# A change to a kernel

A Trainium2 kernel in Tile for eight cores. Each change is traced through the code before it is run; then its result is given, and at the end why.

## The inputs

From the reference program:

~~~python
D_MODEL = 1024
BATCH = 1
SEQ = 128
DEPTH = 2
DEC_BATCH = 1
DEC_SEQ = 512
PAST_LEN = 128
GRID_W = 64
D_A = D_MODEL
FOURIER_GROUPS = 4
FOURIER_GROUP_DIM = D_A // FOURIER_GROUPS
D_B = D_MODEL
CONV_K = 3
FC_IN = 2 * D_A + 4 * D_B
SSD_EXPAND = 2
SSD_D_INNER = SSD_EXPAND * D_MODEL
SSD_HEAD_DIM = 64
SSD_HEADS = SSD_D_INNER // SSD_HEAD_DIM
SSD_GROUPS = 8
SSD_D_STATE = 128
SSD_CONV_DIM = SSD_D_INNER + 2 * SSD_GROUPS * SSD_D_STATE
SSD_IN = SSD_D_INNER + SSD_CONV_DIM + 2 * SSD_HEADS
CHUNK = 128
EPS = 1e-6
kernel_name = "hybrid_fourier_shortconv_ssd_diffusion_step"
_drawn_inputs = setup_float32
def setup_float32(seed: int = 0) -> dict:
    key = jax.random.key(0)
    ks = jax.random.split(key, 24)
    nrm = lambda k, shape, s: jax.random.normal(k, shape, jnp.float32) * s
    ne = (DEPTH + 1) // 2
    no = DEPTH // 2
    dt0 = jnp.exp(jax.random.uniform(ks[14], (no, 2, SSD_HEADS), jnp.float32,
                                     minval=math.log(1e-3), maxval=math.log(1e-1)))
    return {
        "x_prompt": nrm(ks[0], (BATCH, SEQ, D_MODEL), 1.0),
        "x_sample": nrm(ks[1], (DEC_BATCH, DEC_SEQ, D_MODEL), 1.0),
        "state_ssm": nrm(ks[2], (DEC_BATCH, no, 2, SSD_HEADS, SSD_HEAD_DIM, SSD_D_STATE), 0.3),
        "c": nrm(ks[3], (DEC_BATCH, D_MODEL), 1.0),
        "c_ctx": nrm(ks[4], (D_MODEL,), 1.0),
        "w_mod": nrm(ks[5], (DEPTH, D_MODEL, 3 * D_MODEL), D_MODEL ** -0.5),
        "b_mod": nrm(ks[6], (DEPTH, 3 * D_MODEL), 0.02),
        "norm_g": 1.0 + nrm(ks[7], (DEPTH, D_MODEL), 0.02),
        "fc_w_in": nrm(ks[8], (ne, D_MODEL, FC_IN), D_MODEL ** -0.5),
        "fc_conv_w": nrm(ks[9], (ne, CONV_K, D_B), CONV_K ** -0.5),
        "fc_w_out": nrm(ks[10], (ne, D_A + D_B, D_MODEL), (D_A + D_B) ** -0.5),
        "ssd_w_in": nrm(ks[11], (no, D_MODEL, SSD_IN), D_MODEL ** -0.5),
        "ssd_conv_w": nrm(ks[12], (no, CONV_K, SSD_CONV_DIM), CONV_K ** -0.5),
        "ssd_conv_b": nrm(ks[13], (no, SSD_CONV_DIM), 0.02),
        "ssd_dt_bias": dt0 + jnp.log(-jnp.expm1(-dt0)),
        "ssd_a_log": jnp.log(jax.random.uniform(ks[15], (no, 2, SSD_HEADS), jnp.float32, minval=1.0, maxval=16.0)),
        "ssd_d": 1.0 + nrm(ks[16], (no, SSD_HEADS), 0.1),
        "ssd_norm_g": 1.0 + nrm(ks[17], (no, SSD_D_INNER), 0.02),
        "ssd_w_out": nrm(ks[18], (no, SSD_D_INNER, D_MODEL), SSD_D_INNER ** -0.5),
        "final_norm_g": 1.0 + nrm(ks[19], (D_MODEL,), 0.02),
    }
def setup_float32(seed=0):
    import zlib
    import numpy as np
    out = dict(_drawn_inputs(seed))
    spreads = {}
    factors = {'ssd_d': 4.353, 'ssd_norm_g': 6.856, 'final_norm_g': 2.801}
    for name, (base, spread) in spreads.items():
        noise = np.random.default_rng([zlib.crc32(name.encode()), seed]).standard_normal(out[name].shape)
        drawn = base * np.exp(spread * noise) if base else spread * noise
        out[name] = jnp.asarray(drawn.astype(out[name].dtype))
    for name, factor in factors.items():
        out[name] = (out[name] * factor).astype(out[name].dtype)
    return out
def setup_inputs():
    return {k: jnp.asarray(v).astype(jnp.bfloat16) for k, v in setup_float32(0).items()}
~~~

## The kernel

This version passes the check below.

~~~python
import numpy as np
import ml_dtypes
import concourse.bass as bass
from concourse import mybir
BF = mybir.dt.bfloat16
F32 = mybir.dt.float32
ACT = mybir.ActivationFunctionType
ALU = mybir.AluOpType
EPS = 1e-6
GROUPS = [list(range(8))]
def input_shard_spec():
    return {
        "w_mod": (None, None, ("core_a", "core_b", "hbm")),
        "b_mod": (None, ("core_a", "core_b", "hbm")),
    }
TAGS = {
    "fap0": "hea", "fap1": "heb", "fap2": "w_x", "fap3": "w_z", "sta": "dbig", "fab0": "hmS", "fab1": "dbig", "faa0": "wm0", "faa1": "wm1", "buf_s": "w_u",
    "M0": "w_za", "M1": "w_c", "M2": "w_v", "M3": "w_b", "M4": "w_zb",
    "xbcs": "xTa0", "hin": "xTa1", "szs": "zts", "yUs": "yTs", "xd0": "szas", "xd1": "szbs", "xd2": "cSs", "xd3": "bSs",
    "hep": "xTp", "fop": "xr",
    **{f"{n}{l}{g}": f"{n}{g}" for n in ("send", "recv") for l in range(2) for g in "abp"},
}
def _bf(a):
    return np.ascontiguousarray(np.asarray(a, np.float64).astype(np.float32).astype(ml_dtypes.bfloat16))
def _tables():
    i = np.arange(128)
    ident = np.eye(128)
    upper = (i[:, None] <= i[None, :]).astype(np.float64)
    lower = (i[:, None] >= i[None, :]).astype(np.float64)
    s_lt_j = (i[None, :] < i[:, None]).astype(np.float64)
    j_lt_s = (i[:, None] < i[None, :]).astype(np.float64)
    masks = np.stack([ident, upper, lower, s_lt_j, j_lt_s, np.ones((128, 128))], axis=1)
    def dft(n):
        m = np.arange(n)
        ang = 2 * np.pi * ((m[:, None] * m[None, :]) % n) / n
        return np.cos(ang), np.sin(ang)
    c, s = dft(512)
    sc = 1.0 / np.sqrt(512 * 256)
    big = np.stack([c * sc, -s * sc], axis=1)
    c, s = dft(128)
    sc = 1.0 / np.sqrt(128 * 256)
    small = np.stack([c * sc, -s * sc], axis=1)
    c, s = dft(256)
    halves = np.stack(
        [np.concatenate([c[:, h * 128:(h + 1) * 128], s[:, h * 128:(h + 1) * 128]], axis=1) for h in range(2)]
    )
    return _bf(masks), _bf(big), _bf(small), _bf(halves)
class _Ordered:
    def __init__(self, tc, engine):
        self.tc, self.engine = tc, engine
    def __getattr__(self, name):
        def call(*args, **kwargs):
            return self.tc.keep_in_program_order(getattr(self.engine, name)(*args, **kwargs))
        return call
def kernel(tc, ins, outs):
    nc = tc.nc
    G = nc.gpsimd
    V, S, T = [_Ordered(tc, e) for e in (nc.vector, nc.scalar, nc.tensor)]
    t_masks, t_big, t_small, t_halves = _tables()
    d_masks = nc.inline_tensor(t_masks, name="tmasks")
    d_big = nc.inline_tensor(t_big, name="tdftbig")
    d_small = nc.inline_tensor(t_small, name="tdftsmall")
    d_halves = nc.inline_tensor(t_halves, name="tdfthalves")
    pid = nc.sync.partition_id()
    with tc.sbuf_pool(name="sb", bufs=1) as P, tc.tile_pool(name="ps", bufs=1, space=bass.MemoryType.PSUM) as PS:
        def sb(shape, dt, name):
            return P.tile(shape, dt, name=name, tag=TAGS.get(name, name))
        def ps(shape, dt=F32, name="acc", tag="s"):
            return PS.tile(shape, dt, name=name, tag=tag, bufs={"s": 6, "p": 2}[tag])
        def load(dst, src):
            return nc.sync.dma_start(out=dst, in_=src)
        def dep(a, b, sync):
            cls = mybir.DependencyClass.Sync if sync else mybir.DependencyClass.NoSync
            tc.add_manual_dep(a.ins, b.ins.name, mybir.DependencyInfo(cls, mybir.DependencyReason.DATA), reason="order")
        def bcast_send(dsts, srcs, stream, **pat):
            with tc.collective(replica_groups=GROUPS, shared_outs=[d[:] for d in dsts], sems=len(dsts), stream=stream) as cc:
                for i, (d, s_) in enumerate(zip(dsts, srcs)):
                    cc.remote_dma_broadcast_einops(d[:], s_[:], remote_sem=cc.sems[i], **pat)
                sent = next(i for i in reversed(nc.cur_bb.bb.instructions) if i.engine == mybir.EngineType.Pool)
                for i, d in enumerate(dsts):
                    cc.wait_inc(cc.sems[i], 16, acquire=[d[:]])
            return sent
        xo = sb([80, 1024], BF, "xo")
        xs_own = ins["x_sample"][0].rearrange("(f r t) d -> f r t d", f=2, t=32)
        for f in range(2):
            load(xo[32 * f:32 * f + 32], xs_own[f, bass.ds(pid, 1)].rearrange("r t d -> (r t) d"))
        load(xo[64:80], ins["x_prompt"][0][bass.ds(pid * 16, 16), :])
        masks = sb([128, 6, 128], BF, "masks")
        load(masks[:, 0], d_masks[:, 0, :])
        cond = sb([128, 2, 8], BF, "cond")
        load(cond[:, 0], ins["c"][0].rearrange("(p k) -> p k", k=8))
        load(cond[:, 1], ins["c_ctx"][:].rearrange("(p k) -> p k", k=8))
        wm = [sb([128, 8, 384], BF, f"wm{l}") for l in range(2)]
        wmv = ins["w_mod"][0].rearrange("(p k) n -> p k n", k=8)
        load(wm[0][:, 0:4], wmv[:, 0:4])
        load(wm[0][:, 4:8], wmv[:, 4:8])
        bm = sb([1, 2, 384], BF, "bm")
        load(bm[:], ins["b_mod"][:, :].unsqueeze(0))
        ng = sb([128, 2, 8], BF, "ng")
        load(ng[:, 0], ins["norm_g"][0].rearrange("(k p) -> p k", p=128))
        ident, m_up, m_lo, m_sj, m_js, m_one = [masks[:, i, :] for i in range(6)]
        fcw = ins["fc_w_in"][0].rearrange("(k p) n -> p k n", p=128)
        w_u = sb([128, 8, 256], BF, "w_u")
        load(w_u[:], fcw[:, :, bass.ds((pid // 2) * 256, 256)])
        S.preload_act_table(ACT.Silu)
        epsb = sb([128, 1], F32, "epsb")
        V.memset(epsb[:], EPS)
        neghalf = sb([128, 2], F32, "neghalf")
        V.memset(neghalf[:], -0.5)
        one2 = sb([1, 2], BF, "one2")
        V.memset(one2[:], 1.0)
        cvs = sb([128, 8, 66], BF, "cvs")
        cvp = sb([128, 130], BF, "cvp")
        V.memset(cvs[:], 0.0)
        V.memset(cvp[:], 0.0)
        ssq = sb([80, 2], F32, "ssq")
        rr = sb([80, 1], F32, "rr")
        junk = sb([80, 512], BF, "junk")
        junk2 = sb([80, 512], BF, "junk2")
        xr = sb([80, 1024], BF, "xr")
        S.activation(junk[:], xo[:, 0:512], ACT.Square, accum_out=ssq[:, 0:1])
        V.tensor_tensor_reduce(junk2[:], xo[:, 512:1024], xo[:, 512:1024], 1.0, 0.0, ALU.mult, ALU.add, ssq[:, 1:2])
        V.tensor_tensor(rr[:], ssq[:, 0:1], ssq[:, 1:2], ALU.add)
        V.tensor_scalar(rr[:], rr[:], 1.0 / 1024, EPS, ALU.mult, ALU.add)
        G.tensor_tensor(rr[:], rr[:], neghalf[0:80, 0:1], ALU.pow)
        condf = sb([128, 8, 2], BF, "condf")
        S.activation(condf[:], cond[:].rearrange("p c k -> p k c"), ACT.Silu)
        nT = [sb([128, 4, 64], BF, f"nT{h}") for h in range(2)]
        nP = sb([128, 8, 16], BF, "nP")
        for h in range(2):
            V.tensor_scalar_mul(xr[:, h * 512:(h + 1) * 512], xo[:, h * 512:(h + 1) * 512], rr[:, 0:1])
        for h in range(2):
            tp = ps([128, 4, 80], BF, name="tp")
            for k in range(4):
                T.transpose(tp[:, k], xr[:, (4 * h + k) * 128:(4 * h + k + 1) * 128], ident[0:80, 0:80])
            V.tensor_copy(nT[h][:], tp[:, :, 0:64])
            S.activation(nP[:, 4 * h:4 * h + 4], tp[:, :, 64:80], ACT.Copy)
        def mod_half(l, tag):
            mine = sb([128, 3, 2], F32, f"modmine{l}")
            acc = ps([128, 3, 2], name="modps", tag=tag)
            for j in range(3):
                for k in range(8):
                    T.matmul(acc[:, j], wm[l][:, k, j * 128:(j + 1) * 128], condf[:, k, :], start=(k == 0), stop=False)
                T.matmul(acc[:, j], bm[:, l, j * 128:(j + 1) * 128], one2[:], start=False, stop=True)
            g = V.tensor_copy(mine[:], acc[:])
            return mine, sb([128, 8, 3, 2], F32, f"modall{l}"), g
        def mod_finish(l, every):
            flat = every[:].rearrange("p r j c -> p (r j) c")
            amod = sb([128, 8, 2], F32, f"amod{l}")
            V.scalar_tensor_tensor(amod[:], flat[:, 8:16, :], 1.0, ng[:, l].unsqueeze(2).to_broadcast([128, 8, 2]), ALU.add, ALU.mult)
            return flat, amod
        mine0, every0, gate0 = mod_half(0, "s")
        xTa = [sb([128, 8, 4, 64], BF, f"xTa{h}") for h in range(2)]
        xTp = sb([128, 8, 8, 16], BF, "xTp")
        with tc.collective(replica_groups=GROUPS, shared_outs=[xTa[0][:], xTa[1][:], xTp[:], every0[:]], sems=4) as cc:
            cc.remote_dma_broadcast_einops(xTa[0][:], nT[0][:], remote_sem=cc.sems[0], repeat="R p k t -> S p R k t")
            cc.remote_dma_broadcast_einops(every0[:], mine0[:], remote_sem=cc.sems[3], repeat="R p j c -> S p R j c")
            cc.remote_dma_broadcast_einops(xTa[1][:], nT[1][:], remote_sem=cc.sems[1], repeat="R p k t -> S p R k t")
            cc.remote_dma_broadcast_einops(xTp[:], nP[:], remote_sem=cc.sems[2], repeat="R p k t -> S p R k t")
            for i, d in enumerate((xTa[0], xTa[1], xTp, every0)):
                cc.wait_inc(cc.sems[i], 16, acquire=[d[:]])
        mod0, amod0 = mod_finish(0, every0)
        def late(dst, src):
            i = load(dst, src)
            dep(i, gate0, True)
            return i
        w_sec = {}
        def load_sec(i, nm):
            w_sec[nm] = sb([128, 8, 128], BF, "w_" + nm)
            late(w_sec[nm][:], fcw[:, :, bass.ds(pid * 128 + 1024 * i, 128)])
        load_sec(1, "za")
        load_sec(3, "c")
        load_sec(4, "v")
        dftc = sb([128, 2, 256], BF, "dftc")
        late(dftc[:], d_halves[:, :, :].rearrange("h (k p) n -> p h k n", p=128)[:, bass.ds(pid % 2, 1)].rearrange("p h k n -> p (h k) n"))
        load_sec(2, "b")
        fcv = sb([128, 3], BF, "fcv")
        late(fcv[:], ins["fc_conv_w"][0].rearrange("t c -> c t")[bass.ds(pid * 128, 128), :])
        load_sec(5, "zb")
        late(masks[:, 1:6], d_masks[:, 1:6, :])
        dbig = sb([128, 4, 2, 512], BF, "dbig")
        late(dbig[:], d_big[:, :, :].rearrange("(m p) c l -> p m c l", p=128))
        wo = sb([128, 2, 1024], BF, "wo")
        for i in range(2):
            late(wo[:, i], ins["fc_w_out"][0][bass.ds(pid * 128 + 1024 * i, 128), :])
        dsmall = sb([128, 2, 128], BF, "dsmall")
        late(dsmall[:], d_small[:, :, :])
        late(wm[1][:], ins["w_mod"][1].rearrange("(p k) n -> p k n", k=8))
        late(ng[:, 1], ins["norm_g"][1].rearrange("(k p) -> p k", p=128))
        sw = ins["ssd_w_in"][0].rearrange("(k p) n -> p k n", p=128)
        w_B = sb([128, 8, 128], BF, "w_B")
        w_C = sb([128, 8, 128], BF, "w_C")
        w_x = sb([128, 8, 256], BF, "w_x")
        w_z = sb([128, 8, 256], BF, "w_z")
        late(w_B[:], sw[:, :, bass.ds(pid * 128 + 4096, 128)])
        late(w_C[:], sw[:, :, bass.ds(pid * 128 + 5120, 128)])
        late(w_x[:], sw[:, :, bass.ds(pid * 256 + 2048, 256)])
        w_dt = sb([128, 8, 2, 4], BF, "w_dt")
        for d in range(2):
            late(w_dt[:, :, d], sw[:, :, bass.ds(pid * 4 + 6144 + 32 * d, 4)])
        h0 = sb([128, 2, 2, 128], BF, "h0")
        for d in range(2):
            late(h0[:, d], ins["state_ssm"][0, 0, d].rearrange("h p n -> (h p) n")[bass.ds(pid * 256, 256), :].rearrange("(j q) n -> q j n", q=128))
        dtb = sb([128, 2, 4], BF, "dtb")
        alog = sb([128, 2, 4], BF, "alog")
        cvw = sb([128, 4, 3], BF, "cvw")
        cvb = sb([128, 4], BF, "cvb")
        dsk = sb([128, 2], BF, "dsk")
        sng = sb([128, 2], BF, "sng")
        gfT = sb([128, 8], BF, "gfT")
        cw_v = ins["ssd_conv_w"][0].rearrange("t c -> c t")
        cb_v = ins["ssd_conv_b"][0].unsqueeze(1)
        for i, off in enumerate([(256, 0), (256, 128), (128, 2048), (128, 3072)]):
            late(cvw[:, i], cw_v[bass.ds(pid * off[0] + off[1], 128), :])
            late(cvb[:, i:i + 1], cb_v[bass.ds(pid * off[0] + off[1], 128), :])
        late(dtb[:], ins["ssd_dt_bias"][0][:, bass.ds(pid * 4, 4)].partition_broadcast(128))
        late(alog[:], ins["ssd_a_log"][0][:, bass.ds(pid * 4, 4)].partition_broadcast(128))
        for hh in range(2):
            for j in range(2):
                late(dsk[hh * 64:(hh + 1) * 64, j:j + 1], ins["ssd_d"][0, :][bass.ds(pid * 4 + 2 * j + hh, 1)].partition_broadcast(64))
        late(sng[:], ins["ssd_norm_g"][0][bass.ds(pid * 256, 256)].rearrange("(j p) -> p j", p=128))
        late(gfT[:], ins["final_norm_g"][:].rearrange("(k p) -> p k", p=128))
        wo2 = sb([128, 2, 1024], BF, "wo2")
        class Stream:
            def __init__(self, nm):
                self.nm, self.s = nm, nm == "s"
                self.n, self.c = (512, 0) if self.s else (128, 1)
                self.nt = self.n // 128
        class Group:
            def __init__(self, nm, st, lo, w, col, c):
                self.nm, self.st, self.lo, self.w, self.col, self.c = nm, st, lo, w, col, c
                self.n = 8 * w
        SS, PP = Stream("s"), Stream("p")
        GA, GB, GP = Group("a", SS, 0, 32, 0, 0), Group("b", SS, 256, 32, 32, 0), Group("p", PP, 0, 16, 64, 1)
        GROUPS3 = (GA, GB, GP)
        SS.hm = sb([128, 8, 512], BF, "hmS")
        PP.hm = sb([128, 8, 128], BF, "hmP")
        for k in range(8):
            src = xTa[k // 4][:, :, k % 4, :].rearrange("p r (f t) -> p f r t", f=2)
            dst = SS.hm[:, k].rearrange("p (f r t) -> p f r t", f=2, t=32)
            if k % 3 != 2:
                V.tensor_scalar(dst, src, amod0[:, k, 0:1], mod0[:, k, 0:1], ALU.mult, ALU.add)
            else:
                S.activation(dst, src, ACT.Identity, scale=amod0[:, k, 0:1], bias=mod0[:, k, 0:1])
        hv = PP.hm[:].rearrange("p k (r t) -> p r k t", t=16)
        for r in range(0, 8, 4):
            for op, m in ((ALU.mult, amod0[:, :, 1:2]), (ALU.add, mod0[:, 0:8, 1:2])):
                G.tensor_tensor(hv[:, r:r + 4], xTp[:, r:r + 4] if op == ALU.mult else hv[:, r:r + 4], m.unsqueeze(1).to_broadcast([128, 4, 8, 16]), op)
        class Layer0:
            def __init__(self, st):
                self.st, self.n, self.tag, nm = st, st.n, st.nm, st.nm
                n = st.n
                self.uT = sb([128, 2, n], BF, "uT" + nm)
                self.sza = sb([128, n], BF, "sza" + nm)
                self.szb = sb([128, n], BF, "szb" + nm)
                self.cS = sb([128, n], BF, "cS" + nm)
                self.bS = sb([128, n], BF, "bS" + nm)
                self.zt = sb([128, st.nt, 256], BF, "zt" + nm)
                st.yT = sb([128, 2, n], BF, "yT" + nm)
            def acc(self):
                return ps([128, self.n])
            def mm(self, w, lo, acc, ks=range(8)):
                for k in ks:
                    T.matmul(acc[:], w[:, k, lo:lo + 128], self.st.hm[:, k], start=(k == 0), stop=(k == 7))
            def u(self):
                accs = [self.acc() for _ in range(2)]
                for k in range(8):
                    for i in range(2):
                        self.mm(w_u, 128 * i, accs[i], [k])
                V.tensor_copy(self.uT[:, 0], accs[0][:])
                S.activation(self.uT[:, 1], accs[1][:], ACT.Copy)
            def sec(self, nm):
                a = self.acc()
                self.mm(w_sec[nm], 0, a)
                if nm == "za":
                    S.activation(self.sza[:], a[:], ACT.Silu)
                elif nm == "zb":
                    S.activation(self.szb[:], a[:], ACT.Silu)
                elif nm == "c":
                    S.activation(self.cS[:], a[:], ACT.Copy)
                elif nm == "b":
                    S.activation(self.bS[:], a[:], ACT.Copy)
                elif self.st.s:
                    V.tensor_tensor(cvs[:, :, 1:65], a[:].rearrange("p (r w) -> p r w", w=64), self.cS[:].rearrange("p (r w) -> p r w", w=64), ALU.mult)
                else:
                    V.tensor_tensor(cvp[:, 1:129], a[:], self.cS[:], ALU.mult)
            def gate_b(self):
                V.tensor_tensor(self.bS[:], self.bS[:], self.szb[:], ALU.mult)
            def z(self):
                for t in range(self.st.nt):
                    zp = ps([128, 256])
                    for i in range(2):
                        T.matmul(zp[:], self.uT[:, i, t * 128:(t + 1) * 128], dftc[:, i, :], start=(i == 0), stop=(i == 1))
                    if t % 2:
                        S.activation(self.zt[:, t], zp[:], ACT.Copy)
                    else:
                        V.tensor_copy(self.zt[:, t], zp[:])
            def conv(self):
                cp = self.acc()
                for i in range(3):
                    if self.st.s:
                        T.matmul(cp[:].rearrange("p (r w) -> p r w", w=64), fdiag[:, i], cvs[:, :, i:i + 64], start=(i == 0), stop=(i == 2))
                    else:
                        T.matmul(cp[:], fdiag[:, i], cvp[:, i:i + 128], start=(i == 0), stop=(i == 2))
                V.tensor_tensor(self.st.yT[:, 1], cp[:], self.bS[:], ALU.mult)
            def y(self):
                yp = self.acc()
                for m in range(self.st.nt):
                    for c in range(2):
                        rhs = dbig[:, m, c, :] if self.st.s else dsmall[:, c, :]
                        T.matmul(yp[:], self.zt[:, m, c * 128:(c + 1) * 128], rhs, start=(m == 0 and c == 0), stop=(m == self.st.nt - 1 and c == 1))
                return V.tensor_tensor(self.st.yT[:, 0], yp[:], self.sza[:], ALU.mult)
        L0 = Layer0(SS)
        L0.u()
        L0.sec("za")
        L0.sec("c")
        fdiag = sb([128, 3, 128], BF, "fdiag")
        L0.sec("v")
        L0.z()
        L0.sec("b")
        for i in range(3):
            V.tensor_scalar_mul(fdiag[:, i], ident, fcv[:, i:i + 1])
        L0.sec("zb")
        L0.gate_b()
        xoT = sb([128, 8, 80], BF, "xoT")
        tp = ps([128, 8, 80], BF, name="tp", tag="p")
        for k in range(8):
            T.transpose(tp[:, k], xo[:, k * 128:(k + 1) * 128], ident[0:80, 0:80])
        V.tensor_copy(xoT[:], tp[:])
        L0.conv()
        gate1 = L0.y()
        mine1, every1, _ = mod_half(1, "p")
        bcast_send([every1], [mine1], "m1", repeat="R p j c -> S p R j c")
        def out_proj(g, w, mod, lay):
            st, c, wd = g.st, g.c, g.w
            send = sb([128, 8, 8, wd], BF, f"send{lay}{g.nm}")
            g.recv = sb([128, 8, 8, wd], BF, f"recv{lay}{g.nm}")
            for k in range(8):
                a = ps([128, g.n], tag="s")
                for i in (1, 0):
                    T.matmul(a[:], w[:, i, k * 128:(k + 1) * 128], st.yT[:, i, g.lo:g.lo + g.n], start=(i == 1), stop=(i == 0))
                dst = send[:, :, k, :]
                av = a[:].rearrange("p (s t) -> p s t", t=wd)
                if k % 2 == 0:
                    g.last = V.tensor_scalar_mul(dst, av, mod[:, 16 + k, c:c + 1])
                else:
                    S.activation(dst, av, ACT.Copy, scale=mod[:, 16 + k, c:c + 1])
            g.sent = bcast_send([g.recv], [send], f"x{g.nm}", rearrange="R p S k t -> S p R k t")
        def reduce(g, extra):
            banks = []
            for h in range(2):
                a = ps([128, 4, g.w], name="red", tag="s")
                T.matmul(a[:], ident, extra[:, 4 * h:4 * h + 4], start=True, stop=False)
                for r in range(8):
                    T.matmul(a[:], ident, g.recv[:, r, 4 * h:4 * h + 4], start=False, stop=(r == 7))
                banks.append(a)
            return banks
        out_proj(GA, wo, mod0, 0)
        out_proj(GB, wo, mod0, 0)
        def late2(dst, src, after):
            dep(load(dst, src), after, True)
        late2(w_z[:], sw[:, :, bass.ds(pid * 256, 256)], GB.last)
        def mid_reduce(g):
            nm, wd = g.nm, g.w
            g.x1 = sb([128, 8, wd], BF, "x1" + nm)
            sq = sb([128, 8, wd], BF, "sq" + nm)
            g.xa = sb([128, 8, wd], BF, "xa" + nm)
            g.red = reduce(g, xoT[:, :, g.col:g.col + wd])
            g.ssp = ps([128, wd], name="ssp", tag="p")
            for h in (0, 1):
                S.activation(sq[:, 4 * h:4 * h + 4], g.red[h][:], ACT.Square)
                V.tensor_tensor(g.xa[:, 4 - 4 * h:8 - 4 * h], g.red[1 - h][:], abc[g.c][:, 4 - 4 * h:8 - 4 * h], ALU.mult)
            g.ssq = sq
        def mid_norm(g):
            nm, wd = g.nm, g.w
            for k in range(8):
                T.matmul(g.ssp[:], m_one, g.ssq[:, k], start=(k == 0), stop=(k == 7))
            lnr = sb([128, wd], F32, "lnr" + nm)
            r1 = sb([128, wd], BF, "r1" + nm)
            S.activation(lnr[:], g.ssp[:], ACT.Ln, scale=1.0 / 1024, bias=epsb[:])
            S.activation(r1[:], lnr[:], ACT.Exp, scale=-0.5)
            hh = sb([128, 8, wd], BF, "hh" + nm)
            V.tensor_tensor(hh[:], g.xa[:], r1[:].unsqueeze(1).to_broadcast([128, 8, wd]), ALU.mult)
            V.tensor_tensor(hh[:], hh[:], sbc[g.c][:], ALU.add)
            g.he = sb([128, 8, 8, wd], BF, "he" + nm)
            bcast_send([g.he], [hh], "y" + nm, repeat="R p k t -> S p R k t")
            g.hl = sb([128, 8, g.n], BF, "hl" + nm)
        def mid_keep(g):
            for h in range(2):
                S.activation(g.x1[:, 4 * h:4 * h + 4], g.red[h][:], ACT.Copy)
        def to_hl(g):
            for q in range(2):
                V.tensor_copy(g.hl[:, 4 * q:4 * q + 4].rearrange("p k (r t) -> p r k t", t=g.w), g.he[:, :, 4 * q:4 * q + 4, :])
        mf = sb([128, 3, 128], F32, "mf")
        cdiag = sb([128, 4, 3, 128], BF, "cdiag")
        ddiag = sb([128, 2, 128], BF, "ddiag")
        hin = sb([128, 4, 2, 256], BF, "hin")
        nega = sb([128, 8], F32, "nega")
        LP = Layer0(PP)
        LP.sec("za")
        LP.sec("zb")
        S.preload_act_table_set("natural_log_exp_and_others")
        LP.u()
        mod1, amod1 = mod_finish(1, every1)
        abc = {0: sb([128, 8, 32], BF, "abc0"), 1: sb([128, 8, 16], BF, "abc1")}
        sbc = {0: sb([128, 8, 32], BF, "sbc0"), 1: sb([128, 8, 16], BF, "sbc1")}
        for c, wd in ((0, 32), (1, 16)):
            V.tensor_copy(abc[c][:], amod1[:, :, c:c + 1].to_broadcast([128, 8, wd]))
            V.tensor_copy(sbc[c][:], mod1[:, 0:8, c:c + 1].to_broadcast([128, 8, wd]))
        mid_reduce(GA)
        LP.sec("c")
        mid_norm(GA)
        LP.sec("v")
        mid_keep(GA)
        mid_reduce(GB)
        LP.z()
        mid_norm(GB)
        LP.sec("b")
        LP.gate_b()
        LP.conv()
        mid_keep(GB)
        LP.y()
        out_proj(GP, wo, mod0, 0)
        late2(wo2[:], ins["ssd_w_out"][0][bass.ds(pid * 256, 256), :].rearrange("(j p) n -> p j n", p=128), GP.last)
        tp = ps([128, 2, 2, 128], BF, name="tp", tag="p")
        for d in range(2):
            for j in range(2):
                T.transpose(tp[:, d, j], h0[:, d, j], ident)
        S.activation(hin[:, 0, 0], tp[:, 0].rearrange("p j n -> p (j n)"), ACT.Copy)
        S.activation(hin[:, 3, 1], tp[:, 1].rearrange("p j n -> p (j n)"), ACT.Copy)
        for st in (SS, PP):
            st.buf = sb([128, 4, st.n + 2], BF, "buf_" + st.nm)
            st.xbc = sb([128, 4, st.n], BF, "xbc" + st.nm)
            st.sz = sb([128, st.nt, 256], BF, "sz" + st.nm)
            st.yT = sb([128, 2, st.n], BF, "yU" + st.nm)
        def constants():
            for i in range(4):
                for tap in range(3):
                    V.tensor_scalar_mul(cdiag[:, i, tap], ident, cvw[:, i, tap:tap + 1])
            V.tensor_copy(mf[:, 0:2], masks[:, 1:3])
            V.tensor_copy(mf[:, 2], m_one)
            for st in (SS, PP):
                V.memset(st.buf[:, :, 0:1], 0.0)
                V.memset(st.buf[:, :, st.n + 1:st.n + 2], 0.0)
            S.activation(nega[:], alog[:].rearrange("p d h -> p (d h)"), ACT.Exp)
        SECW = ((w_x, 0), (w_x, 128), (w_B, 0), (w_C, 0))
        SEQ = (2, 3, 0, 1)
        def proj1(g, i, acc, base):
            w, lo = SECW[i]
            o = acc[:, base:base + g.n]
            for k in range(8):
                if g.st.s:
                    T.matmul(o.rearrange("p (r t) -> p r t", t=g.w), w[:, k, lo:lo + 128], g.he[:, :, k, :], start=(k == 0), stop=(k == 7))
                else:
                    T.matmul(o, w[:, k, lo:lo + 128], g.hl[:, k], start=(k == 0), stop=(k == 7))
        def to_buf(g, i, acc, base, eng):
            dst, src = g.st.buf[:, i, 1 + g.lo:1 + g.lo + g.n], acc[:, base:base + g.n]
            if eng == "v":
                V.tensor_copy(dst, src)
            else:
                S.activation(dst, src, ACT.Copy)
        C40 = [128, 5, 8]
        dtv, dt, aa, dta, dte = [sb(C40, F32, n) for n in ("dtv", "dt", "aa", "dta", "dte")]
        dteb, dtbf = sb(C40, BF, "dteb"), sb(C40, BF, "dtbf")
        ecb = sb([128, 2, 5, 8], BF, "ecb")
        cums = sb([128, 2, 5, 8], F32, "cums")
        ecum = sb([128, 2, 5, 8], F32, "ecum")
        dtbb = dtb[:].rearrange("p d h -> p (d h)")
        gexp = {}
        for g in GROUPS3:
            g.t0, g.nt = (g.lo // 128 if g.st.s else 4), g.n // 128
        def dt_mm(g):
            for t in range(g.nt):
                for k in range(8):
                    T.matmul(dtp[:, g.t0 + t], g.hl[:, k, t * 128:(t + 1) * 128], w_dt[:, k].rearrange("p d h -> p (d h)"), start=(k == 0), stop=(k == 7))
        def dt_chain():
            V.tensor_tensor(dtv[:], dtp[:], dtbb.unsqueeze(1).to_broadcast(C40), ALU.add)
            V.scalar_tensor_tensor(dta[:], dtv[:], -1.0, dtv[:], ALU.mult, ALU.max)
            S.activation(dta[:], dta[:], ACT.Exp, scale=-1.0)
            S.activation(dta[:], dta[:], ACT.Ln, bias=1.0)
            V.scalar_tensor_tensor(dt[:], dtv[:], 0.0, dta[:], ALU.max, ALU.add)
            V.scalar_tensor_tensor(aa[:], dt[:], -1.0, nega[:].unsqueeze(1).to_broadcast(C40), ALU.mult, ALU.mult)
        def decay_mats(t):
            ra = [P.tile([128, 4, 128], BF, name=f"ra{d}{t}", tag=f"ra{d}", bufs=2) for d in range(2)]
            for h in (2, 3):
                G.tensor_tensor(ra[1][:, h], m_lo, aa[:, t, 4 + h:5 + h].to_broadcast([128, 128]), ALU.mult)
            S.activation(ra[1][:, 1], m_lo, ACT.Copy, scale=aa[:, t, 5:6])
            for h in range(4):
                V.tensor_scalar_mul(ra[0][:, h], m_up, aa[:, t, h:h + 1])
            V.tensor_scalar_mul(ra[1][:, 0], m_lo, aa[:, t, 4:5])
            return ra
        def seg(t, ra):
            sg = ps([128, 4, 128], name="sg", tag="p")
            for d in range(2):
                T.matmul(sg[:], (m_sj, m_js)[d], ra[d][:], start=(d == 0), stop=(d == 1))
            gexp[t] = sb([128, 4, 128], BF, f"ge{t}")
            S.activation(gexp[t][:], sg[:], ACT.Exp)
        def cum_mm():
            cum = ps([128, 2, 5, 8], name="cum", tag="p")
            T.matmul(cum[:, 0, :, 0:4], mf[:, 0], aa[:, :, 0:4], start=True, stop=True)
            T.matmul(cum[:, 0, :, 4:8], mf[:, 1], aa[:, :, 4:8], start=True, stop=True)
            T.matmul(cum[:, 1], mf[:, 2], aa[:], start=True, stop=True)
            return cum
        def cum_exp(cum):
            V.tensor_copy(cums[:], cum[:])
            S.activation(ecum[:], cums[:], ACT.Exp)
            V.tensor_tensor(dte[:], cums[:, 1], cums[:, 0], ALU.subtract)
            S.activation(dte[:], dte[:], ACT.Exp)
            V.tensor_tensor(dteb[:], dte[:], dt[:], ALU.mult)
            V.tensor_copy(dtbf[:], dt[:])
            V.tensor_copy(ecb[:], ecum[:])
        held = {}
        def conv_silu(st, i):
            S.activation(st.xbc[:, i], held[i][:], ACT.Silu, bias=cvb[:, i:i + 1])
        def conv1(st, i, hold=False):
            a = held[i] = ps([128, st.n], tag="s")
            for tap in range(3):
                T.matmul(a[:], cdiag[:, i, tap], st.buf[:, i, tap:tap + st.n], start=(tap == 0), stop=(tap == 2))
            if not hold:
                conv_silu(st, i)
        def zproj(g, t):
            a = ps([128, 256], tag="p")
            for k in range(8):
                T.matmul(a[:], g.hl[:, k, t * 128:(t + 1) * 128], w_z[:, k], start=(k == 0), stop=(k == 7))
            S.activation(g.st.sz[:, g.lo // 128 + t], a[:], ACT.Silu)
        accs = {i: ps([128, 512], tag="s") for i in SEQ[:3]}
        to_hl(GA)
        proj1(GA, 2, accs[2], 0)
        constants()
        proj1(GA, 3, accs[3], 0)
        mid_reduce(GP)
        proj1(GA, 0, accs[0], 0)
        mid_norm(GP)
        mid_keep(GP)
        dtp = ps([128, 5, 8], name="dtp", tag="p")
        dt_mm(GA)
        to_hl(GB)
        proj1(GB, 2, accs[2], 256)
        to_buf(GA, 2, accs[2], 0, "s")
        dt_mm(GB)
        to_buf(GB, 2, accs[2], 256, "s")
        to_hl(GP)
        accs[1] = ps([128, 512], tag="s")
        proj1(GB, 3, accs[3], 256)
        to_buf(GA, 3, accs[3], 0, "s")
        dt_mm(GP)
        dt_chain()
        to_buf(GB, 3, accs[3], 256, "s")
        ra = {0: decay_mats(0)}
        proj1(GB, 0, accs[0], 256)
        ra[1] = decay_mats(1)
        conv1(SS, 2, hold=True)
        seg(0, ra[0])
        cum = cum_mm()
        proj1(GA, 1, accs[1], 0)
        seg(1, ra[1])
        ra[2] = decay_mats(2)
        to_buf(GA, 0, accs[0], 0, "v")
        to_buf(GB, 0, accs[0], 256, "s")
        proj1(GB, 1, accs[1], 256)
        cum_exp(cum)
        seg(2, ra[2])
        ra[3] = decay_mats(3)
        conv1(SS, 3, hold=True)
        seg(3, ra[3])
        ra[4] = decay_mats(4)
        to_buf(GA, 1, accs[1], 0, "v")
        to_buf(GB, 1, accs[1], 256, "v")
        paccs = {}
        for i in SEQ:
            if i == 1:
                seg(4, ra[4])
                conv_silu(SS, 2)
                conv_silu(SS, 3)
            paccs[i] = ps([128, 128], tag="s")
            proj1(GP, i, paccs[i], 0)
            to_buf(GP, i, paccs[i], 0, "v")
        for i in SEQ[2:]:
            conv1(SS, i)
        for j in range(2):
            V.tensor_scalar_mul(ddiag[:, j], ident, dsk[:, j:j + 1])
        for j in range(2):
            G.tensor_tensor(wo2[:, j], wo2[:, j], sng[:, j:j + 1].to_broadcast([128, 1024]), ALU.mult)
        xdt, xet, xbt, Mt, sts = {}, {}, {}, {}, {}
        def chunk(g, t):
            st, tc_ = g.st, g.t0 + t
            tok = slice(g.lo + t * 128, g.lo + (t + 1) * 128)
            tp = ps([128, 3, 128], BF, name="tp", tag="s")
            for i in range(3):
                T.transpose(tp[:, i], st.xbc[:, i, tok], ident)
            cb = ps([128, 128], name="cb", tag="s")
            T.matmul(cb[:], st.xbc[:, 2, tok], st.xbc[:, 3, tok], start=True, stop=True)
            xb = xbt[tc_] = sb([128, 3, 128], BF, f"xb{tc_}")
            S.activation(xb[:], tp[:], ACT.Copy)
            x4 = xb[:, 0:2].rearrange("p j (h q) -> p (j h) q", q=64)
            xd = xdt[tc_] = sb([128, 2, 4, 64], BF, f"xd{tc_}")
            xe = xet[tc_] = sb([128, 2, 4, 64], BF, f"xe{tc_}")
            x42 = x4.unsqueeze(1).to_broadcast([128, 2, 4, 64])
            G.tensor_tensor(xe[:], x42, dteb[:, tc_].rearrange("p (d h) -> p d h", d=2).unsqueeze(3).to_broadcast([128, 2, 4, 64]), ALU.mult)
            cbm = sb([128, 2, 128], BF, f"cbm{tc_}")
            M = Mt[tc_] = sb([128, 2, 4, 128], BF, f"M{tc_}")
            V.tensor_tensor(cbm[:], cb[:].unsqueeze(1).to_broadcast([128, 2, 128]), masks[:, 1:3], ALU.mult)
            V.tensor_tensor(M[:], gexp[tc_][:].unsqueeze(1).to_broadcast([128, 2, 4, 128]), cbm[:].unsqueeze(2).to_broadcast([128, 2, 4, 128]), ALU.mult)
            V.tensor_tensor(xd[:, 0], x4, dtbf[:, tc_, 0:4].unsqueeze(2).to_broadcast([128, 4, 64]), ALU.mult)
            G.tensor_tensor(xd[:, 1], x4, dtbf[:, tc_, 4:8].unsqueeze(2).to_broadcast([128, 4, 64]), ALU.mult)
        def state(t):
            sp = ps([128, 2, 256], name="st", tag="s")
            T.matmul(sp[:].rearrange("p d q -> p (d q)"), xbt[t][:, 2], xet[t][:].rearrange("p d h q -> p (d h q)"), start=True, stop=True)
            sts[t] = sb([128, 2, 256], BF, f"st{t}")
            S.activation(sts[t][:], sp[:], ACT.Copy)
        def state_out():
            stp = ps([128, 2, 2, 128], name="stp", tag="p")
            for d in range(2):
                xv = xet[4][:, d].rearrange("p h (q e) -> p e (h q)", e=2)
                for e in range(2):
                    T.matmul(stp[:, d, e], xv[:, e], xbt[4][:, 2], start=True, stop=True)
            stm = sb([128, 2, 2, 128], BF, "stm")
            S.activation(stm[:], stp[:], ACT.Copy)
            sta = sb([128, 8, 2, 2, 128], BF, "sta")
            bcast_send([sta], [stm], "st", repeat="R p d e n -> S p R d e n")
            for d in range(2):
                ov = outs[2][0, 0, d].rearrange("(r h) (q e) n -> (h q) r e n", h=4, e=2)
                nc.sync.dma_start(out=ov, in_=sta[:, :, d])
        def scan(E, d, src, dst):
            dec = ecum[:, 1, src, 4 * d:4 * d + 4].unsqueeze(2).to_broadcast([128, 4, 64])
            E.tensor_tensor(hin[:, dst, d].rearrange("p (h q) -> p h q", q=64), hin[:, src, d].rearrange("p (h q) -> p h q", q=64), dec, ALU.mult)
            E.tensor_tensor(hin[:, dst, d], hin[:, dst, d], sts[src][:, d], ALU.add)
        yyt, ygt, yot, yost = {}, {}, {}, {}
        def intra(g, t):
            st, tc_ = g.st, g.t0 + t
            tok = slice(g.lo + t * 128, g.lo + (t + 1) * 128)
            yy = yyt[tc_] = ps([128, 2, 128], name="yy", tag="s")
            for j in range(2):
                T.matmul(yy[:, j], st.xbc[:, j, tok], ddiag[:, j], start=(j == 0), stop=False, skip_group_check=True)
            for d in range(2):
                for h in range(4):
                    T.matmul(yy[:, h // 2, (h % 2) * 64:(h % 2) * 64 + 64], Mt[tc_][:, d, h], xdt[tc_][:, d, h], start=False, stop=(not st.s and d == 1 and h == 3), skip_group_check=True)
        def inter(t):
            tok = slice(t * 128, (t + 1) * 128)
            yo = ps([128, 8, 64], name="yo", tag="p")
            T.matmul(yo[:].rearrange("p h q -> p (h q)"), SS.xbc[:, 3, tok], hin[:, t].rearrange("p d q -> p (d q)"), start=True, stop=True)
            yost[t] = P.tile([128, 2, 256], BF, name=f"yos{t}", tag="yos", bufs=2)
            V.tensor_tensor(yost[t][:].rearrange("p d (h q) -> p (d h) q", q=64), yo[:], ecum[:, 0, t].unsqueeze(2).to_broadcast([128, 8, 64]), ALU.mult)
        def merge(t):
            for d in range(2):
                T.matmul(yyt[t][:].rearrange("p j q -> p (j q)"), ident, yost[t][:, d], start=False, stop=(d == 1), skip_group_check=True)
        s1 = sb([128, 5], F32, "s1")
        rd = {t: sb([128, 128], BF, f"rd{t}") for t in range(5)}
        def gate_y(g, t):
            tc_ = g.t0 + t
            yg = ygt[tc_] = sb([128, 256], BF, f"yg{tc_}")
            V.tensor_tensor(yg[:], yyt[tc_][:].rearrange("p j q -> p (j q)"), g.st.sz[:, g.lo // 128 + t], ALU.mult)
            sq2 = P.tile([128, 256], BF, name=f"sq2{tc_}", tag="sq2", bufs=2)
            S.activation(sq2[:], yg[:], ACT.Square, accum_out=s1[:, tc_:tc_ + 1])
        def norm_y(g):
            sl = slice(g.t0, g.t0 + g.nt)
            S.activation(s1[:, sl], s1[:, sl], ACT.Ln, scale=1.0 / 256, bias=epsb[:])
            S.activation(s1[:, sl], s1[:, sl], ACT.Exp, scale=-0.5)
            for t in range(g.nt):
                tc_ = g.t0 + t
                V.tensor_scalar_mul(rd[tc_][:], ident, s1[:, tc_:tc_ + 1])
        def turn_y(g):
            for t in range(g.nt):
                tc_ = g.t0 + t
                tp = ps([128, 2, 128], name="tp", tag="s")
                for j in range(2):
                    T.matmul(tp[:, j], ygt[tc_][:, j * 128:(j + 1) * 128], rd[tc_][:], start=(j == 0), stop=(j == 1), skip_group_check=True)
                S.activation(g.st.yT[:, :, g.lo + t * 128:g.lo + (t + 1) * 128], tp[:], ACT.Copy)
        gfb = sb([128, 8, 32], BF, "gfb")
        def tail_a(g):
            g.red = reduce(g, g.x1[:])
            g.sq = sb([128, 8, g.w], BF, "sq" + g.nm)
            g.x2 = sb([128, 8, g.w], BF, "xa" + g.nm)
            for h in (0, 1):
                S.activation(g.sq[:, 4 * h:4 * h + 4], g.red[h][:], ACT.Square)
                V.tensor_tensor(g.x2[:, 4 - 4 * h:8 - 4 * h], g.red[1 - h][:], gfb[:, 4 - 4 * h:8 - 4 * h, 0:g.w], ALU.mult)
        def tail_b(g):
            nm, wd = g.nm, g.w
            ssp = ps([wd, 1], name="ssp", tag="p")
            for k in range(8):
                T.matmul(ssp[:], g.sq[:, k], m_one[:, 0:1], start=(k == 0), stop=(k == 7))
            tps = []
            for h in (1, 0):
                tp = ps([wd, 4, 128], BF, name="tp", tag="s")
                for k in range(4):
                    T.transpose(tp[:, k], g.x2[:, 4 * h + k], ident)
                tps.insert(0, tp)
            r3 = sb([wd, 1], F32, "r3" + nm)
            S.activation(r3[:], ssp[:], ACT.Ln, scale=1.0 / 1024, bias=epsb[0:wd])
            S.activation(r3[:], r3[:], ACT.Exp, scale=-0.5)
            fo = [sb([wd, 512], BF, f"fo{nm}{h}") for h in range(2)]
            V.tensor_scalar_mul(fo[0][:], tps[0][:].rearrange("p k c -> p (k c)"), r3[:, 0:1])
            S.activation(fo[1][:], tps[1][:].rearrange("p k c -> p (k c)"), ACT.Copy, scale=r3[:, 0:1])
            m = 1 if g.st.s else 2
            n = 512 // m
            fas = [sb([wd, 8, n], BF, f"fa{nm}{h}") for h in range(2 * m)]
            bcast_send(fas, [fo[h // m][:, (h % m) * n:(h % m + 1) * n] for h in range(2 * m)], f"z{nm}", repeat="R p n -> S p R n")
            out = outs[1][0][g.lo:g.lo + 256] if g.st.s else outs[0][0]
            ov = out.rearrange("(r t) n -> t r n", t=wd)
            for h in range(2 * m):
                nc.sync.dma_start(out=ov[:, :, h * n:(h + 1) * n], in_=fas[h][:])
        for i in SEQ:
            conv1(PP, i)
        zproj(GA, 0)
        chunk(GA, 0)
        chunk(GP, 0)
        zproj(GA, 1)
        state(0)
        chunk(GA, 1)
        zproj(GP, 0)
        state_out()
        zproj(GB, 0)
        state(1)
        scan(V, 0, 0, 1)
        chunk(GB, 0)
        intra(GP, 0)
        gate_y(GP, 0)
        zproj(GB, 1)
        state(2)
        scan(V, 0, 1, 2)
        chunk(GB, 1)
        intra(GA, 0)
        state(3)
        S.preload_act_table_set("natural_log_exp_and_others")
        scan(V, 0, 2, 3)
        scan(G, 1, 3, 2)
        scan(G, 1, 2, 1)
        scan(G, 1, 1, 0)
        intra(GB, 1)
        inter(3)
        norm_y(GP)
        intra(GB, 0)
        inter(2)
        turn_y(GP)
        merge(3)
        gate_y(GB, 1)
        intra(GA, 1)
        inter(1)
        merge(2)
        gate_y(GB, 0)
        norm_y(GB)
        inter(0)
        merge(1)
        gate_y(GA, 1)
        turn_y(GB)
        merge(0)
        gate_y(GA, 0)
        norm_y(GA)
        out_proj(GB, wo2, mod1, 1)
        turn_y(GA)
        out_proj(GP, wo2, mod1, 1)
        V.tensor_copy(gfb[:], gfT[:].unsqueeze(2).to_broadcast([128, 8, 32]))
        out_proj(GA, wo2, mod1, 1)
        with tc.issue_after(GA.sent):
            tail_a(GB)
            tail_b(GB)
            tail_a(GP)
            tail_b(GP)
            tail_a(GA)
            tail_b(GA)
~~~

## The check

Each version is built for the chip and then run in the instruction-level simulator with its race detector on. The run must end, and the outputs must be finite and agree with the reference within bounds. A version can fail by a data race, a semaphore race, a deadlock, NaN or inf, wrong values, a read of memory that it has not written, or a refusal by the build. The simulator fills memory that was never written with NaN and refuses most reads of bytes that still belong to an earlier tile. Tile gives a tile its slot at its first write; tiles of one tag take their slots in the order in which the code first writes them, while other ready work may be reordered; a deadlock over slots is found when the kernel is built.

## Change 1, to the kernel above

~~~diff
--- before.py
+++ after.py
@@ -2,6 +2,7 @@
 import ml_dtypes
 import concourse.bass as bass
 from concourse import mybir
+from concourse.libnrt import PhysicalAddress, get_dma_mask_from_physical, logical_to_physical_core_id
 BF = mybir.dt.bfloat16
 F32 = mybir.dt.float32
 ACT = mybir.ActivationFunctionType
@@ -14,7 +15,7 @@
         "b_mod": (None, ("core_a", "core_b", "hbm")),
     }
 TAGS = {
-    "fap0": "hea", "fap1": "heb", "fap2": "w_x", "fap3": "w_z", "sta": "dbig", "fab0": "hmS", "fab1": "dbig", "faa0": "wm0", "faa1": "wm1", "buf_s": "w_u",
+    "sta": "dbig", "faa": "wm0", "fab": "wm1", "fap": "xr", "buf_s": "w_u",
     "M0": "w_za", "M1": "w_c", "M2": "w_v", "M3": "w_b", "M4": "w_zb",
     "xbcs": "xTa0", "hin": "xTa1", "szs": "zts", "yUs": "yTs", "xd0": "szas", "xd1": "szbs", "xd2": "cSs", "xd3": "bSs",
     "hep": "xTp", "fop": "xr",
@@ -80,6 +81,18 @@
                 for i, d in enumerate(dsts):
                     cc.wait_inc(cc.sems[i], 16, acquire=[d[:]])
             return sent
+        def gather_to_first(dst, src, stream, slot):
+            with tc.collective(replica_groups=GROUPS, shared_outs=[dst[:]], sems=1, stream=stream) as cc:
+                for arm in tc.SwitchCoreId([mybir.EngineType.Pool]):
+                    rank = arm.logical % 8
+                    first = arm.logical - rank
+                    def phys(r):
+                        return logical_to_physical_core_id(first + r, arm.node_id_4)
+                    to = PhysicalAddress.from_phys(phys(0), node_id=arm.node_id_4)
+                    cc.remote_dma(slot(rank), src[:], remote_sem=cc.sems[0], pid=to.pnc, routing_id=to.rid, dma_engine_mask=get_dma_mask_from_physical(phys(rank), phys(0)))
+                    if rank == 0:
+                        total = sum(get_dma_mask_from_physical(phys(r), phys(0)).bit_count() for r in range(8))
+                        cc.wait_inc(cc.sems[0], total, acquire=[dst[:]])
         xo = sb([80, 1024], BF, "xo")
         xs_own = ins["x_sample"][0].rearrange("(f r t) d -> f r t d", f=2, t=32)
         for f in range(2):
@@ -360,6 +373,8 @@
         def late2(dst, src, after):
             dep(load(dst, src), after, True)
         late2(w_z[:], sw[:, :, bass.ds(pid * 256, 256)], GB.last)
+        for g in GROUPS3:
+            g.fa = sb([128, g.w // 16, 1024], BF, "fa" + g.nm)
         def mid_reduce(g):
             nm, wd = g.nm, g.w
             g.x1 = sb([128, 8, wd], BF, "x1" + nm)
@@ -399,6 +414,8 @@
         LP = Layer0(PP)
         LP.sec("za")
         LP.sec("zb")
+        for g in GROUPS3:
+            V.memset(g.fa[:], 0.0)
         S.preload_act_table_set("natural_log_exp_and_others")
         LP.u()
         mod1, amod1 = mod_finish(1, every1)
@@ -688,17 +705,14 @@
             r3 = sb([wd, 1], F32, "r3" + nm)
             S.activation(r3[:], ssp[:], ACT.Ln, scale=1.0 / 1024, bias=epsb[0:wd])
             S.activation(r3[:], r3[:], ACT.Exp, scale=-0.5)
-            fo = [sb([wd, 512], BF, f"fo{nm}{h}") for h in range(2)]
-            V.tensor_scalar_mul(fo[0][:], tps[0][:].rearrange("p k c -> p (k c)"), r3[:, 0:1])
-            S.activation(fo[1][:], tps[1][:].rearrange("p k c -> p (k c)"), ACT.Copy, scale=r3[:, 0:1])
-            m = 1 if g.st.s else 2
-            n = 512 // m
-            fas = [sb([wd, 8, n], BF, f"fa{nm}{h}") for h in range(2 * m)]
-            bcast_send(fas, [fo[h // m][:, (h % m) * n:(h % m + 1) * n] for h in range(2 * m)], f"z{nm}", repeat="R p n -> S p R n")
+            fo = sb([wd, 1024], BF, f"fo{nm}")
+            V.tensor_scalar_mul(fo[:, 0:512], tps[0][:].rearrange("p k c -> p (k c)"), r3[:, 0:1])
+            S.activation(fo[:, 512:1024], tps[1][:].rearrange("p k c -> p (k c)"), ACT.Copy, scale=r3[:, 0:1])
+            m = 128 // wd
+            fa = g.fa
+            gather_to_first(fa, fo, f"z{nm}", lambda r: fa[(r % m) * wd:(r % m + 1) * wd, r // m])
             out = outs[1][0][g.lo:g.lo + 256] if g.st.s else outs[0][0]
-            ov = out.rearrange("(r t) n -> t r n", t=wd)
-            for h in range(2 * m):
-                nc.sync.dma_start(out=ov[:, :, h * n:(h + 1) * n], in_=fas[h][:])
+            nc.sync.dma_start(out=out.rearrange("(j p) n -> p j n", p=128), in_=fa[:])
         for i in SEQ:
             conv1(PP, i)
         zproj(GA, 0)
~~~

### Trace

1. Hunks in order.
   - Import: adds `PhysicalAddress`, `get_dma_mask_from_physical` and `logical_to_physical_core_id`.
   - `TAGS`: drops `fap0`-`fap3`, `fab0`, `fab1`, `faa0`, `faa1`; adds `"faa": "wm0"`, `"fab": "wm1"`, `"fap": "xr"`; `"sta": "dbig"` and `"buf_s": "w_u"` stay. The unchanged line `"hep": "xTp", "fop": "xr"` stays below.
   - `gather_to_first`: one semaphore per collective, one `remote_dma` per rank, a wait on rank 0 only.
   - After `late2(w_z...)`: `g.fa = sb([128, g.w // 16, 1024], BF, "fa" + g.nm)` for a, b, p.
   - After `LP.sec("zb")`: `V.memset(g.fa[:], 0.0)` three times.
   - `tail_b`: two `fo` tiles become one `[wd, 1024]` tile named `f"fo{nm}"`; the broadcast and its per-piece output DMAs become the gather and one output DMA.

2. Sizes per partition. `faa` and `fab` are 2 * 1024 * 2 = 4096 B, inside `wm0`/`wm1` at 8 * 384 * 2 = 6144 B. `fap` is 1 * 1024 * 2 = 2048 B, equal to `xr` at 1024 * 2 = 2048 B. New untagged names are `foa` and `fob`, 2048 B each; before, `foa0`, `foa1`, `fob0`, `fob1` took 1024 B each, the same sum. `fop0` and `fop1` (2048 B together) disappear. The space does not grow from these.

3. Does the gather layout place every token? GA: `wd` = 32, m = 4. Rank 0 goes to rows 0:32, j = 0; rank 3 to rows 96:128, j = 0; rank 5 to rows 32:64, j = 1; rank 7 to rows 96:128, j = 1. The output view `"(j p) n -> p j n"` gives token 128*j + p, so rank 5 lands at 160 = 5 * 32. GP: `wd` = 16, m = 8, rank 7 at rows 112:128, j = 0. Source `fo` is `[wd, 1024]` and the slot is `[wd, 1024]`. The layout covers all rows.

4. Can the remote writes meet the memset on rank 0? `shared_outs=[dst[:]]` names `fa` in the collective, and `cc.wait_inc(..., acquire=[dst[:]])` precedes the read in the same core's stream. The peers' permission to write comes from that collective's own ready signal. The helper's internals are not printed, so this is not pressed further.

5. Semaphore count. Rank 0 waits for `sum(... .bit_count() for r in range(8))` over the same masks that the senders pass as `dma_engine_mask`. The terms are the same calls with the same arguments, r = 0 to 7. Whether a remote DMA adds one per masked engine is decided by code that is not printed; the Trainium skill states that each participating SDMA engine posts its own +1, which is consistent with this total.

6. What do ranks 1 to 7 output? They do not wait, and their `fa` holds the memset zeros when `nc.sync.dma_start(out=..., in_=fa[:])` runs. Their copies of `outs[0]` and `outs[1]` would be zeros. The earlier version filled them on every core. Which cores' outputs are compared is not printed, so this is a possible value fault only.

7. Tag order for `wm0`. Its first tile is read by `mod_half(0, "s")` on the tensor engine; `faa` is first written by the memset after `LP.sec("zb")`. No third tile takes the tag. For `wm1`, the readers are in `mod_half(1, "p")`, traced before both `out_proj(GA, ...)` and the memset. Those slots can be handed on with ordinary waits.

8. Tag order for `xr`. The first tile is `xr`, written by `V.tensor_scalar_mul(xr[...])` and read by the transposes into `tp`, all early. The second is `fap`, through `"fap": "xr"`, first written by the memset. Is there a third? The new line in `tail_b` is `fo = sb([wd, 1024], BF, f"fo{nm}")`. With nm = "p" the name is `fop`. `sb` uses `tag=TAGS.get(name, name)`, and the retained entry `"fop": "xr"` makes the tag `xr`. Before, the names were `fop0` and `fop1`, which no entry matched, so the entry had no effect. Now it does.

9. Is there one slot or more? `P` is `tc.sbuf_pool(name="sb", bufs=1)`, and `sb` passes no `bufs`. The tag `xr` therefore has one slot, and the sequence through it is `xr`, `fap`, `fop`.

10. Follow the lives in `tail_b(GP)`. `fap` takes the slot at `V.memset(g.fa[:], 0.0)`. Its later accesses are `gather_to_first(fa, fo, ...)`, through `shared_outs`, `slot(rank)` and `acquire`, and then `nc.sync.dma_start(..., in_=fa[:])`. Its release depends on all of these accessors. `fop` has its first write at `V.tensor_scalar_mul(fo[:, 0:512], ...)`, which needs the slot and so needs `fap` released.

11. Does the chain close on itself? The gather reads `src[:]`, which is `fo`, so it needs both writes of `fo`. Write of `fop` waits for the release of `fap`; release of `fap` waits for the gather and the output DMA; the gather waits for the write of `fop`. That is a cycle on one slot. Reordering other work cannot break it, because each link is a data or slot dependency. Could `fop` take the slot before `fap`? The tiles of a tag are first written in code order, and the memset is far earlier; in addition `V` is `_Ordered`, which keeps the vector stream in program order.

12. Do GA and GB share this? Their sources are named `foa` and `fob`, with no `TAGS` entry, so each has its own tag and slot. `tail_b(GB)` passes, and the cycle is met in `tail_b(GP)`. Its later half, `S.activation(fo[:, 512:1024], ...)`, would be stuck behind the same slot.

13. Other replaced tags. `fab1` had shared `dbig` with `sta`; only `sta` follows `dbig` now. `fab0` on `hmS`, `fap0` on `hea`, `fap1` on `heb` and `fap2`/`fap3` on `w_x`/`w_z` are gone, and nothing new takes them.

14. Operands. The memset writes SBUF from the vector engine, and `foa`/`fob`/`fop` take PSUM reads by vector and scalar engines into SBUF, as the two halves did before. These are allowed.

15. Ranking. The slot cycle on `xr` between `fap` and `fop` is certain on every schedule and arises while the kernel is built, ahead of any question of zeros on ranks 1 to 7. The forecast is that the build finds a deadlock over the single `xr` slot in `tail_b(GP)`.

Verdict before the run: it deadlocks (chance of passing: 3 in 100).

### Result

The version deadlocked.

~~~text
concourse.bass_interp.DeadlockException: Deadlock detected!
Tile fop_2287 (needed by I-2289, InstActivation from kernel.py::54) is waiting for a slot of tag 'xr' of pool 'sb' (bufs=1); all of that tag's slots are held by fap_526.
If the tiles on a line above must be live at the same time, raise bufs= for their tag or give some of them another tag.
Core 0, ins I-2293, BassTileSwitchBlock from kernel.py::86 deadlocked waiting for instruction I-2289, InstActivation from kernel.py::54 to complete in instruction I-2293
Core 0, ins I-2293, BassTileSwitchBlock from kernel.py::86 deadlocked waiting for instruction I-2288, InstTensorScalarPtr from kernel.py::54 to complete in instruction I-2293
Core 0, ins I-2870, InstDMACopy from kernel.py::715 deadlocked waiting for instruction I-2659, InstRemoteWaitInc from kernel.py::95 to complete in instruction I-2870
Core 0, ins I-2870, InstDMACopy from kernel.py::715 deadlocked waiting for instruction I-2785, InstRemoteWaitInc from kernel.py::95 to complete in instruction I-2870
Core 0, ins I-2870, InstDMACopy from kernels/kernel
~~~

## Trying a fix

Steps 8 to 11 found it: `fop_2287` waits for `fap_526` on tag `xr` with `bufs=1`. The retained `"fop": "xr"` is the fault. `fop` needs a slot apart from `fap`; dropping that entry supplies one and leaves the new gather intact. The last message line is cut.

~~~diff
--- before.py
+++ after.py
@@ -19,5 +19,5 @@
     "M0": "w_za", "M1": "w_c", "M2": "w_v", "M3": "w_b", "M4": "w_zb",
     "xbcs": "xTa0", "hin": "xTa1", "szs": "zts", "yUs": "yTs", "xd0": "szas", "xd1": "szbs", "xd2": "cSs", "xd3": "bSs",
-    "hep": "xTp", "fop": "xr",
+    "hep": "xTp",
     **{f"{n}{l}{g}": f"{n}{g}" for n in ("send", "recv") for l in range(2) for g in "abp"},
 }
~~~

`fop` gets a slot of its own, so its writes no longer wait for the gather that reads them. It takes 2048 B per partition, the sum that `fop0` and `fop1` took in the passing kernel, so space should hold. The remaining risks are the zeros on ranks 1 to 7, if their outputs are compared, and the mask totals that rank 0 awaits. Neither looks likely enough to outweigh the cure. Chance of passing: 79 in 100.

The patched version passed the check.

The run confirms that the build completes and the check passes, zeros on ranks 1 to 7 included; the patched version was not run on a chip. The patch cures the fault and adds no order. It keeps the whole change and gives up only the reuse of `xr` by `fop`, 2048 B per partition more than the failing version. Dropping `"fap": "xr"` instead would also part the two tiles, at the same price.

## Why change 1 failed

The rule is in the message: tiles that must be live together cannot share a tag with one slot. Here a gather's source and its destination are both live while it runs, and `sb` passes no `bufs`, so `xr` has only the pool's one slot.

Before the change, the `"fop": "xr"` entry was dead, because GP's source tiles were named `fop0` and `fop1`, and no gathered tile used `xr`.

On a chip. The build stops while the instructions are being ordered, so no program exists and nothing reaches a chip.

The trace in hindsight. Step 8 decided it, by building the name `fop` and finding the old entry; steps 9 to 11 then close the cycle on one slot.

Step 6 is false in "They do not wait": a reader after the switch waits for the largest count over its arms, and the join pads the other arms up to it. Step 1's "a wait on rank 0 only" has the same fault: only rank 0 declares the count, but the output DMA waits on every rank. That ranks 1 to 7 read the memset zeros stands; the patched version has this too and passed, so the check accepts it.

Step 10 gives the vector write as the first write, which is code order; the message names an activation as needing the slot.

Steps 4 and 5 lean on unprinted collective internals; the run of the patched version raised no complaint there. The sizes in step 2 and the placements in step 3 recount correctly.

To carry over. When a change renames tiles that take their tag from a name table, look up every new name in the whole table, retained entries included. If two tiles then share a one-slot tag, check that the earlier one's last access does not need the later one's data.
